# A change to a kernel

A Trainium2 kernel in Tile for eight cores. Each change is traced through the code before it is run; then its result is given, and at the end why.

## The inputs

From the reference program:

~~~python
D_MODEL = 1024
BATCH = 1
SEQ = 1024
DEPTH = 2
N_MIXERS = 4
DN_ALPHA = (2.0 * DEPTH) ** 0.25
DN_BETA = (8.0 * DEPTH) ** -0.25
LN_EPS = 1e-5
GDN_HEADS = 8
GDN_DK = D_MODEL // GDN_HEADS
GDN_DV = D_MODEL // GDN_HEADS
GDN_CONV = 4
GDN_CHUNK = 64
RET_HEADS = 4
RET_DK = D_MODEL // RET_HEADS
RET_DV = 2 * D_MODEL // RET_HEADS
RET_CHUNK = 128
RET_ROPE_BASE = 10000.0
GMLP_CHUNK = 128
GMLP_WIDTH = 2 * D_MODEL
GMLP_GROUPS = 8
SB_HEADS = 16
SB_DH = D_MODEL // SB_HEADS
SB_BLOCK = 128
FFN_HIDDEN = ((8 * D_MODEL // 3 + 255) // 256) * 256
FFN_CONV = 3
kernel_name = 'hybrid_interleaved_gdn_ret_gmlp_sb_trunk'
F32 = jnp.float32
~~~

The reference program's inputs, by name, type and shape, before any split over the cores:

~~~text
x: bfloat16 [1, 1024, 1024]
c: bfloat16 [1, 1024]
cond_w: bfloat16 [1024, 1024]
cond_b: bfloat16 [1024]
ada_w: bfloat16 [2, 1024, 6144]
ada_b: bfloat16 [2, 6144]
ln_g: bfloat16 [2, 2, 1024]
ln_b: bfloat16 [2, 2, 1024]
ffn_up: bfloat16 [2, 1024, 5632]
ffn_conv_w: bfloat16 [2, 3, 2816]
ffn_conv_b: bfloat16 [2, 2816]
ffn_down: bfloat16 [2, 2816, 1024]
gdn_w_in: bfloat16 [1024, 4112]
gdn_conv_w: bfloat16 [4, 3072]
gdn_a_log: bfloat16 [8]
gdn_dt_bias: bfloat16 [8]
gdn_norm_w: bfloat16 [128]
gdn_w_out: bfloat16 [1024, 1024]
ret_w_in: bfloat16 [1024, 6144]
ret_w_out: bfloat16 [2048, 1024]
gmlp_w_in: bfloat16 [1024, 4096]
gmlp_ln_g: bfloat16 [2048]
gmlp_ln_b: bfloat16 [2048]
gmlp_w_s: bfloat16 [8, 128, 128]
gmlp_b_s: bfloat16 [8, 128]
gmlp_w_out: bfloat16 [2048, 1024]
sb_w_in: bfloat16 [1024, 3072]
sb_w_out: bfloat16 [1024, 1024]
~~~

## The kernel

This version passes the check below. Parts that the changes do not touch are left out, as marked.

~~~python
import math
from contextlib import ExitStack
import ml_dtypes
import numpy as np
import concourse.bass as bass
from concourse import mybir
BF = mybir.dt.bfloat16
F32 = mybir.dt.float32
AF = mybir.ActivationFunctionType
OP = mybir.AluOpType
AX = mybir.AxisListType
GROUPS = [list(range(8))]
# ... lines 13 to 32 left out
def _lvmasks():
# ... lines 34 to 36 left out
    for lv in range(1, 7):
        s = 1 << lv
        out.append(-1.0 * (((i // s) % 2 == 1) & (i // (2 * s) == c // s)))
    return np.stack(out, 1)
def _rope():
# ... lines 42 to 46 left out
    for h in range(4):
# ... lines 48 to 50 left out
        tabs.append(np.stack([c * up, s * up, c * dn, s * dn], 1))
    return np.stack(tabs, 0)
def kernel(tc, ins, outs):
    nc = tc.nc
    V, S, P = nc.vector, nc.scalar, nc.gpsimd
# ... lines 56 to 62 left out
    def after(dma, trig):
        tc.add_manual_dep(
            dma.ins,
            trig.ins.name,
# ... lines 67 to 77 left out
    def act_set(name):
        f = S.preload_act_table_set(name)
# ... lines 80 to 82 left out
    def ACT(*a, **k):
        r = S.activation(*a, **k)
        if tab_state["fence"] is not None:
            nosync(r, tab_state["fence"])
        tab_state["used"].append(r)
# ... lines 88 to 110 left out
    with ExitStack() as st:
# ... lines 112 to 149 left out
        P.memset(half[:], -0.5)
        P.memset(phalf[:], 0.5)
        P.memset(vf[:], 0.0)
# ... lines 153 to 157 left out
        wu = pool.tile([128, 8, 2, 352], BF, name="wu", tag="wu", bufs=1)
        pend = []
        def later(out_ap, in_ap):
            pend.append((out_ap, in_ap))
        def feed(trig, n):
            for o, i in pend[:n]:
                after(nc.sync.dma_start(out=o, in_=i), trig)
            del pend[:n]
# ... lines 166 to 170 left out
        def load_wu(l):
            t = wu if l == 0 else pool.tile([128, 8, 2, 352], BF, name="wu", tag="wu", bufs=1)
# ... lines 173 to 177 left out
        def load_wd(l, t):
            dn = ins["ffn_down"][l].rearrange("(r c) n -> c r n", r=8)
            return load_w16(dn[t * 128:t * 128 + (128 if t < 2 else 96)], f"wd{l}{t}")
# ... lines 181 to 186 left out
        def outproj(pairs, py=None, part=(0, 1)):
            if py is None:
                py = ps("py", tag="L")
            a0, a1 = (len(pairs) * part[0]) , (len(pairs) * part[1])
            for i in range(int(round(a0)), int(round(a1))):
                a, w = pairs[i]
                for c in range(8):
                    T.matmul(py[:, c * 64:(c + 1) * 64], lhsT=w[:, c * 128:(c + 1) * 128], rhs=a, start=(i == 0 and c == 0), stop=(i == len(pairs) - 1 and c == 7))
            return py
        def ln_a(py, h, gi):
            py = py[:].rearrange("p (c t) -> p c t", c=8)
            tsq = pool.tile([128, 8, 2, 64], BF, name="tsq", tag="tsq", bufs=2)
            yg = pool.tile([128, 8, 64], F32, name="yg", tag="yg", bufs=1)
            for c4 in range(2):
                cs = slice(c4 * 4, c4 * 4 + 4)
                V.tensor_mul(yg[:, cs], py[:, cs], gcolT[:, gi, cs].unsqueeze(2).to_broadcast([128, 4, 64]))
                V.scalar_tensor_tensor(tsq[:, cs, 0, :], xaT[h][:, cs], ALPHA, yg[:, cs], OP.mult, OP.add)
                S.activation(tsq[:, cs, 1, :], tsq[:, cs, 0, :], AF.Square)
            return tsq
        def ln_b(tsq):
            pst = ps("pst", tag="st")
            for c in range(8):
                T.matmul(pst[:, 0:128], lhsT=meanw[:], rhs=tsq[:, c], start=(c == 0), stop=(c == 7))
            return pst
        def ln_rstd(pst):
            var = pool.tile([128, 64], F32, name="var", tag="var", bufs=2)
            rst = pool.tile([128, 64], F32, name="rst", tag="rst", bufs=2)
            S.activation(var[:], pst[:, 0:64], AF.Square)
            V.tensor_sub(var[:], pst[:, 64:128], var[:])
            ACT(rst[:], var[:], AF.Ln, bias=epst[:, 0:1])
            ACT(rst[:], rst[:], AF.Exp, scale=-0.5)
            return pst[:, 0:64], rst
        def ln_c(tsq, pst, h, gi, stage):
# ... lines 220 to 222 left out
            with tc.collective(replica_groups=GROUPS, shared_outs=[hflat[h][:]], sems=4) as cc:
                mean, rst = ln_rstd(pst)
# ... lines 225 to 228 left out
                for q in range(4):
# ... lines 230 to 234 left out
                    S.activation(mine[:, k, :], xn[:, k, :], AF.Identity, scale=affA[:, stage, k:k + 1], bias=affB[:, stage, k:k + 1])
                    incs.append(cc.remote_dma_broadcast_einops(
                        hT[h][:, :, ks, :].rearrange("p r k t -> p r (k t)"), mine[:, ks, :].rearrange("p k t -> p (k t)"), remote_sem=cc.sems[q], repeat="R p f -> S p R f"))
# ... lines 238 to 243 left out
        def ffn_mm(wu, h, t, ks=range(8), pgu=None):
            w = 128 if t < 2 else 96
            if pgu is None:
                pgu = [ps("pf") for g in range(2)]
            for k in ks:
                for g in range(2):
                    T.matmul(pgu[g][0:w, :], lhsT=wu[:, k, g, t * 128:t * 128 + w], rhs=rhs_(h, k), start=(k == 0), stop=(k == 7))
            return pgu
        def ffn_act(l, fp, pgu, h, t, tails):
# ... lines 253 to 259 left out
            S.copy(gr[0:w, 2:514], pgu[0][0:w, :])
# ... lines 261 to 272 left out
            V.tensor_mul(cc_[0:w, :], pgu[1][0:w, :], cc_[0:w, :])
# ... lines 274 to 282 left out
        def ffn_send(cc, i, rcs, act, h, t):
            w = 128 if t < 2 else 96
            incs = cc.remote_dma_broadcast_einops(rcs[h, t][0:w], act[0:w], remote_sem=cc.sems[i], rearrange="R p S f -> S p R f")
            cc.wait_inc(cc.sems[i], incs, acquire=[rcs[h, t][0:w]])
            return cc.last_trigger
        def ffn_pairs(h, rcs, wd):
            return [(rcs[h, t][0:w, r, :], wd[t][0:w, r, :]) for t, w in ((0, 128), (1, 128), (2, 96)) for r in range(8)]
        fp = st.enter_context(tc.sbuf_pool(name="ffn", bufs=1, reuse_waits="tile"))
        with tc.sbuf_pool(name="gdn", bufs=1) as gp:
# ... lines 292 to 300 left out
            cw = gp.tile([128, 8, 128], BF, name="cw", tag="sq")
# ... lines 302 to 352 left out
            trig0 = gather(rec[:, :, 0:16], part[:, 0:16], "R p f -> S p R f")
# ... lines 354 to 376 left out
            wgo = load_w16(ins["gdn_w_out"].rearrange("(k p) n -> p k n", p=128), "wgo")
            load_wu(0)
            feed(trig0, 8)
# ... lines 380 to 387 left out
            def x_ev(hf, kp, px):
                for k2 in range(2):
# ... lines 390 to 392 left out
                    else:
                        S.activation(hG[hf][:, k, :], px[:, k2 * 512:k2 * 512 + 512], AF.Identity, scale=affA[:, 0, k:k + 1], bias=mod[:, k:k + 1])
# ... lines 395 to 410 left out
            def u_proj(g, hf, eng):
                box = {}
                def unit(k):
                    if k == 0:
                        if hf == 0:
                            raws[g] = gp.tile([128, 1028], BF, name=f"raw{g}")
                            P.memset(raws[g][:, 0:3], 0.0)
                            qkv[g] = gp.tile([128, 1024], BF, name=f"qkv{g}")
                        box["p"] = ps("pr")
                    T.matmul(box["p"][:], lhsT=wg[:, g, k, :], rhs=hG[hf][:, k, :], start=(k == 0), stop=(k == 7))
                    if k == 7:
                        eng(raws[g][:, 3 + hf * 512:515 + hf * 512], box["p"][:])
                return [lambda k=k: unit(k) for k in range(8)]
            diag = gp.tile([128, 12, 128], BF, name="diag")
            def u_conv(g, hf, log=False):
                box = {}
                def unit(j):
                    if j == 0:
                        box["p"] = ps("pc")
                    pc = box["p"]
                    T.matmul(pc[:], lhsT=diag[:, g * 4 + j, :], rhs=raws[g][:, hf * 512 + j:hf * 512 + j + 512], start=(j == 0), stop=(j == 3))
                    if j == 3:
                        th = gp.tile([128, 512], F32, name="th", tag="th", bufs=2)
                        o = qkv[g][:, hf * 512:hf * 512 + 512]
                        if log:
                            ACT(th[:], pc[:], AF.Exp, scale=-2.0)
                            V.tensor_scalar(th[:], th[:], 1e30, 1.0, OP.min, OP.add)
                            ACT(th[:], th[:], AF.Ln)
                            ACT(th[:], th[:], AF.Exp, scale=-1.0)
                            V.scalar_tensor_tensor(o, th[:], 2.0, pc[:], OP.mult, OP.mult)
                        else:
                            ACT(th[:], pc[:], AF.Tanh)
                            V.scalar_tensor_tensor(o, th[:], 1.0, pc[:], OP.add, OP.mult)
                return [lambda j=j: unit(j) for j in range(4)]
            def run(us):
                for u in us:
                    u()
            queue = []
            def F(n):
                for _ in range(min(n, len(queue))):
# ... lines 451 to 458 stand in the diff
                        for k in range(8):
                            T.matmul(pz[:, n2 * 130:n2 * 130 + 130], lhsT=tok_(n, k), rhs=wz[:, k, :], start=(k == 0), stop=(k == 7))
                    n0 = 4 * hf + 2 * h2
                    pz3 = pz[:, 0:260].rearrange("p (n c) -> p n c", n=2)
                    V.tensor_copy(ab[:, n0:n0 + 2, :], pz3[:, :, 128:130])
                    S.copy(zs[:, n0:n0 + 2, :], pz3[:, :, 0:128])
            def zsilu(hf):
                z4 = zs[:, 4 * hf:4 * hf + 4, :]
                th = gp.tile([128, 512], F32, name="th", tag="th", bufs=2)
                ACT(th[:].rearrange("p (n d) -> p n d", n=4), z4, AF.Tanh, scale=0.5)
                V.scalar_tensor_tensor(z4, th[:].rearrange("p (n d) -> p n d", n=4), 1.0, z4, OP.add, OP.mult)
                P.tensor_mul(z4, z4, nwh[:].unsqueeze(1).to_broadcast([128, 4, 128]))
            def bc4(a, hf):
                return a[:, 4 * hf:4 * hf + 4].unsqueeze(2).to_broadcast([128, 4, 128])
            av, nv, eb1, sp, g_ = small("av"), small("nv"), small("eb1"), small("sp"), small("g_")
            ngc, gls, egl, ekd, egc, nk = small("ngc"), small("gls"), small("egl"), small("ekd"), small("egc"), small("nk")
            sn, den = small("sn"), small("den")
            ssq, rms, ssqq = small("ssq"), small("rms"), small("ssqq")
            ghl = gp.tile([128, 2, 8], BF, name="ghl")
            rgs = {}
            def decay_a(hf):
                h = slice(4 * hf, 4 * hf + 4)
                V.tensor_scalar_add(av[:, h], ab[:, h, 0], dtb[:])
                S.activation(nv[:, h], av[:, h], AF.Abs)
                ACT(nv[:, h], nv[:, h], AF.Exp, scale=-1.0)
                ACT(nv[:, h], nv[:, h], AF.Ln, bias=1.0)
                ACT(eb1[:, h], ab[:, h, 1], AF.Exp, scale=-1.0)
# ... lines 486 to 493 left out
            def decay_b(hf):
                h = slice(4 * hf, 4 * hf + 4)
                pgc = ps("pgc", tag="L")
                for i in range(2):
                    T.matmul(pgc[:, 0:4], lhsT=msk[:, 0, :], rhs=ghl[:, i, h], start=(i == 0), stop=(i == 1))
                for i in range(2):
                    T.matmul(pgc[:, 8:12], lhsT=onesb, rhs=ghl[:, i, h], start=(i == 0), stop=(i == 1))
                V.tensor_scalar_mul(ngc[:, h], pgc[:, 0:4], -1.0)
                V.tensor_copy(gls[:, h], pgc[:, 8:12])
                p2 = ps("pgb2")
                for i in range(2):
                    T.matmul(p2[:], lhsT=onesb, rhs=rgs[hf][i][:], start=(i == 0), stop=False)
                T.matmul(p2[:], lhsT=ident, rhs=msk[:, 3, :].unsqueeze(1).to_broadcast([128, 4, 128]), start=False, stop=True)
                for n in range(hf * 4, hf * 4 + 4):
                    ACT(emi[:, n, :], p2[:, (n % 4) * 128:(n % 4) * 128 + 128], AF.Exp, bias=ngc[:, n:n + 1])
            egbs = {}
            def decay_c(hf):
                h = slice(4 * hf, 4 * hf + 4)
                p1 = ps("pgb")
                for i in range(2):
                    T.matmul(p1[:], lhsT=onesb, rhs=rgs[hf][i][:], start=(i == 0), stop=(i == 1))
                ACT(egc[:, h], ngc[:, h], AF.Exp, scale=-1.0)
                ACT(egl[:, h], gls[:, h], AF.Exp)
                V.tensor_add(ekd[:, h], gls[:, h], ngc[:, h])
                ACT(ekd[:, h], ekd[:, h], AF.Exp)
                egbs[hf] = gp.tile([128, 512], BF, name="egb", tag="egb", bufs=2)
                ACT(egbs[hf][:], p1[:], AF.Exp)
                V.tensor_scalar_mul(egc[:, h], egc[:, h], -1.0)
# ... lines 522 to 524 left out
            def gram(hf):
# ... lines 526 to 539 left out
                P.tensor_tensor(nk[:, h], den[:, h], phalf[:, 0:4], OP.pow)
                for n in range(4 * hf, 4 * hf + 4):
                    V.scalar_tensor_tensor(AT[:, n, :], pa[:, (n % 4) * 128:(n % 4) * 128 + 128], sn[:, n:n + 1], emi[:, n, :], OP.mult, OP.mult)
            def inv_a(hf):
                am = gp.tile([128, 4, 128], BF, name="am", tag="am", bufs=1)
                V.tensor_mul(am[:], AT[:, hf * 4:hf * 4 + 4, :], msk[:, 2, :].unsqueeze(1).to_broadcast([128, 4, 128]))
                tt = gp.tile([128, 512], BF, name=f"TT{hf}")
                V.tensor_sub(tt[:].rearrange("p (n d) -> p n d", n=4), ib, am[:])
                TT[hf] = tt
                return am
            def inv_b(hf, am):
                tm = gp.tile([128, 512], BF, name=f"Tm{hf}")
                pt0 = ps("pt0", BF, 1024)
                for n in range(4):
                    T.transpose(pt0[:, n * 128:(n + 1) * 128], am[:, n, :], ident)
                V.tensor_sub(tm[:].rearrange("p (n d) -> p n d", n=4), ib, pt0[:, 0:512].rearrange("p (n d) -> p n d", n=4))
                Tm[hf] = tm
# ... lines 557 to 559 left out
            def inv_u(hf, lv):
                s = 1 << lv
                U = gp.tile([128, 512], BF, name="U", tag="U", bufs=3)
                V.memset(U[:], 0.0)
                pu = ps("pu")
                for n in range(4):
                    T.matmul(pu[:, n * 64:(n + 1) * 64], lhsT=AT[:, hf * 4 + n, :], rhs=sel(Tm[hf][:], 0, s, n), start=True, stop=True)
                V.tensor_mul(
                    U[:].rearrange("p (n m two s) -> p n m two s", n=4, two=2, s=s)[:, :, :, 0, :],
                    pu[:, 0:256].rearrange("p (n m s) -> p n m s", n=4, s=s),
                    lvm[:, lv - 1, :].rearrange("p (m s) -> p m s", s=s).unsqueeze(1).to_broadcast([128, 4, 64 // s, s]),
                )
                return U
            def inv_t(hf, lv, U):
                s = 1 << lv
                if lv < 6:
                    pt1 = ps("pt1")
                    for n in range(4):
                        T.matmul(pt1[:, n * 64:(n + 1) * 64], lhsT=TT[hf][:, n * 128:(n + 1) * 128], rhs=sel(U[:], 0, s, n), start=True, stop=True)
                    tsel = sel(Tm[hf][:], 0, s)
                    V.tensor_add(tsel, tsel, pt1[:, 0:256].rearrange("p (m s) -> p m s", s=s))
                pt2 = ps("pt2")
                for n in range(4):
                    T.matmul(pt2[:, n * 64:(n + 1) * 64], lhsT=U[:, n * 128:(n + 1) * 128], rhs=sel(TT[hf][:], 1, s, n), start=True, stop=False)
                    T.matmul(pt2[:, n * 64:(n + 1) * 64], lhsT=ident, rhs=sel(TT[hf][:], 1, s, n), start=False, stop=True)
                S.copy(sel(TT[hf][:], 1, s), pt2[:, 0:256].rearrange("p (m s) -> p m s", s=s))
            kp_ = gp.tile([128, 8, 128], BF, name="kp")
            xaT = [pool.tile([128, 8, 64], BF, name="xaT", tag=f"xaT{h}", bufs=2) for h in range(2)]
            nwh = gp.tile([128, 128], BF, name="nwh")
            def f_k(hf):
                h = slice(4 * hf, 4 * hf + 4)
                pk = ps("pk", BF, 1024)
                for n in range(4):
                    T.transpose(pk[:, n * 128:(n + 1) * 128], qkv[1][:, (4 * hf + n) * 128:(4 * hf + n + 1) * 128], ident)
                kt = gp.tile([128, 4, 128], BF, name="kt", tag="kt", bufs=1)
                S.copy(kt[:], pk[:, 0:512].rearrange("p (n d) -> p n d", n=4))
                P.tensor_mul(kxbv[:, h, 0:128], kt[:], bc4(egc, hf))
                P.tensor_mul(kp_[:, h], kt[:], bc4(ekd, hf))
            def f_v(hf):
                h = slice(4 * hf, 4 * hf + 4)
                pk = ps("pvt", BF, 1024)
                for n in range(4):
                    T.transpose(pk[:, n * 128:(n + 1) * 128], qkv[2][:, (4 * hf + n) * 128:(4 * hf + n + 1) * 128], ident)
                V.tensor_mul(kxbv[:, h, 128:256], pk[:, 0:512].rearrange("p (n d) -> p n d", n=4), bc4(nk, hf))
            def f_q1(hf):
                h = slice(4 * hf, 4 * hf + 4)
# ... lines 606 to 612 stand in the diff
                    T.matmul(pb[:, (n % 4) * 128:(n % 4) * 128 + 128], lhsT=kT[:, n * 128:(n + 1) * 128], rhs=qT[:, n * 128:(n + 1) * 128], start=True, stop=True)
                V.tensor_mul(PT[:, h, :], pb[:].rearrange("p (n d) -> p n d", n=4), emi[:, h, :])
                return sq
            def f_q2(hf, sq):
                h = slice(4 * hf, 4 * hf + 4)
                pq = ps("pq")
                for n in range(4):
                    T.matmul(pq[:, n:n + 1], lhsT=sq[:, n * 128:(n + 1) * 128], rhs=onesb[:, 0:1], start=True, stop=True)
                V.tensor_scalar(ssqq[:, h], pq[:, 0:4], 1e-6, 1.28e-4, OP.add, OP.mult)
            def f_x():
                pk = ps("pxr", BF, 1024)
                for k in range(8):
                    T.transpose(pk[:, k * 128:(k + 1) * 128], xres[:, k * 128:(k + 1) * 128], ident)
                for h in range(2):
                    S.copy(xaT[h][:], pk[:].rearrange("p (n h d) -> p n h d", n=8, h=2)[:, :, h, :])
            def f_vec():
                pv3 = ps("pv3", BF)
                T.transpose(pv3[:, 0:64], vb[:], ident[0:64, 0:64])
                for t in range(3):
                    w = 128 if t < 2 else 96
                    T.transpose(pv3[0:w, 128 + t * 16:144 + t * 16], vf[:, t * 128:t * 128 + w], ident[0:16, 0:16])
                V.tensor_copy(vcol[:], pv3[:, 0:64])
                V.tensor_copy(fcol[:, 0:2], pv3[:, 128:160].rearrange("p (t c) -> p t c", t=2))
                V.tensor_copy(fcol[0:96, 2], pv3[0:96, 160:176])
            hold = {}
            mvs = {}
            def mv(q):
                pm2 = ps("pm2")
                matvecs(q, pm2, 0)
                V.tensor_copy(part[:, 16 * q:16 * q + 16], pm2[:, 0:16])
            def mv_send():
                mvs["trig"] = gather(rec[:, :, 16:96], part[:, 16:96], "R p f -> S p R f")
            def ops_a(hf):
                for h2 in (2 * hf, 2 * hf + 1):
                    pw = ps("pw")
                    for n in (2 * h2, 2 * h2 + 1):
                        T.matmul(pw[:, (n % 2) * 256:(n % 2) * 256 + 256], lhsT=TT[n // 4][:, (n % 4) * 128:(n % 4) * 128 + 128], rhs=kxbv[:, n, :], start=True, stop=True)
                    for n in (2 * h2, 2 * h2 + 1):
                        pws = pw[:, (n % 2) * 256:(n % 2) * 256 + 256]
                        if n % 2 == 0:
                            V.tensor_scalar_mul(wv[:, n, :], pws, sn[:, n:n + 1])
                        else:
                            S.mul(wv[:, n, :], pws, sn[:, n:n + 1])
            def ops_x(hf):
# ... lines 657 to 659 left out
                S.copy(XT[:, hf * 4:hf * 4 + 4, :], px2[:].rearrange("p (n d) -> p n d", n=4))
# ... lines 661 to 666 left out
            ga = [gp.tile([128, 8, 64], BF, name=f"ga{h}") for h in range(2)]
            oss = gp.tile([128, 4, 128], BF, name="oss", bufs=1)
            Sbs = []
            def chain(n, Sf):
# ... lines 671 to 675 left out
                Sf2 = gp.tile([128, 128], F32, name="Sf", tag="Sf", bufs=2)
# ... lines 677 to 679 left out
                else:
                    V.scalar_tensor_tensor(Sb[:], Sf[:], egl[:, n:n + 1], pc_, OP.mult, OP.add)
                    V.scalar_tensor_tensor(Sf2[:], Sf[:], egl[:, n:n + 1], pc_, OP.mult, OP.add)
                Sbs.append(Sb)
                return Sf2
            def post_a(h):
# ... lines 686 to 693 left out
                S.activation(sqo[:], po[:], AF.Square)
                V.tensor_reduce(ssq[:, b:b + 4], sqo[:].rearrange("p (n d) -> p n d", n=4), AX.X, OP.add)
                V.scalar_tensor_tensor(rms[:, b:b + 4], ssq[:, b:b + 4], 1.0 / 128, ssqq[:, b:b + 4], OP.mult, OP.add)
                if h == 0:
                    P.tensor_tensor(rms[:, b:b + 4], rms[:, b:b + 4], half[:, 0:4], OP.pow)
                else:
                    ACT(rms[:, b:b + 4], rms[:, b:b + 4], AF.Ln)
                    ACT(rms[:, b:b + 4], rms[:, b:b + 4], AF.Exp, scale=-0.5)
                for m in range(b, b + 4):
                    cm = slice((m % 4) * 128, (m % 4) * 128 + 128)
                    V.scalar_tensor_tensor(oss[:, m % 4, :], po[:, cm], rms[:, m:m + 1], zs[:, m, :], OP.mult, OP.mult)
            def post_b(h):
                pg2 = ps("pg2", BF, 1024)
                for m in range(4):
                    T.transpose(pg2[:, m * 128:m * 128 + 128], oss[:, m, :], ident)
                S.copy(go[h][:].rearrange("p s t -> p (s t)"), pg2[:, 0:512])
                return a2a(ga[h][:], go[h][:], "R p S f -> S p R f")
            def mods():
                V.tensor_reduce(mod[:, 16:96], rec[:, :, 16:96].rearrange("p r f -> p f r"), AX.X, OP.add)
                V.tensor_add(mod[:, 16:96], mod[:, 16:96], vac[:, 16:96])
                for i in range(4):
                    c0 = (16, 40, 64, 88)[i]
                    V.tensor_scalar_add(gcolT[:, i, :], mod[:, c0:c0 + 8], 1.0)
                for stg, (lnrow, shc) in {1: (0, 24), 2: (1, 48), 3: (2, 72)}.items():
                    gcol = vcol[:, lnrow * 8:lnrow * 8 + 8]
                    bcol = vcol[:, 32 + lnrow * 8:32 + lnrow * 8 + 8]
                    sc = gp.tile([128, 8], F32, name="sc1p", tag="sc1p", bufs=2)
                    V.tensor_scalar_add(sc[:], mod[:, shc + 8:shc + 16], 1.0)
                    V.tensor_mul(affA[:, stg, :], gcol, sc[:])
                    V.tensor_mul(affB[:, stg, :], bcol, sc[:])
# ... lines 724 to 730 stand in the diff
            V.tensor_copy(dcol[:], pv2[:, 0:12])
            for m in (4, 5, 6, 7, 8, 9, 10, 11, 0, 1, 2, 3):
                P.tensor_scalar(diag[:, m, :], ident, dcol[:, m:m + 1], 0.5, OP.mult, OP.mult)
            run(u_proj(1, 0, S.copy))
            pxs = [x_tr(1, kp) for kp in range(2)]
            run(u_conv(1, 0, log=True))
            decay_b(0)
            for kp in range(2):
                x_ev(1, kp, pxs[kp])
            pxs = [x_tr(1, kp) for kp in range(2, 4)]
            scr = wbig.tile([128, 8192], BF, name="scr", tag="w")
            kxbv = scr[:, 0:2048].rearrange("p (n d) -> p n d", n=8)
            PT = scr[:, 7168:8192].rearrange("p (n d) -> p n d", n=8)
            qg = scr[:, 6144:7168]
# ... lines 745 to 763 stand in the diff
                inv_t(0, lv, U)
# ... lines 765 to 827 stand in the diff
            wr = ins["ret_w_in"].rearrange("(k p) n -> p k n", p=128)
            wqk = rw.tile([128, 8, 2, 256], BF, name="wqk")
            wvg = rw.tile([128, 8, 2, 256], BF, name="wvg")
            tab = rw.tile([128, 4, 1024], BF, name="tab")
            if True:
                for g in range(2):
                    later(wqk[:, :, g, :], wr[:, :, bass.ds(hp * 256 + g * 1024, 256)])
                for g in range(2):
                    later(wvg[:, :, g, :], wr[:, :, bass.ds(pid * 256 + 2048 + g * 2048, 256)])
                for g in range(2):
                    later(tab[:, 2 * g:2 * g + 2, :], roped[bass.ds(hp, 1)].rearrange("o p f t -> p (o f) t")[:, 2 * g:2 * g + 2, :])
                wro = [load_w16(ins["ret_w_out"].rearrange("(k p) n -> p k n", p=128)[:, 0:8], "wro0")]
                pgu = ffn_mm(wu, 0, 2)
                acts[0, 2] = ffn_act(0, fp, pgu, 0, 2, tails)
                hts = [(0, 0), (0, 1), (0, 2), (1, 0), (1, 1), (1, 2)]
                with ffn_coll(rcs, hts) as cc:
                    for i, (h, t) in enumerate(hts):
                        if h == 1:
                            pgu = ffn_mm(wu, h, t)
                            acts[h, t] = ffn_act(0, fp, pgu, h, t, tails)
                        feed(ffn_send(cc, i, rcs, acts[h, t], h, t), (2, 2, 2, 2, 2, 0)[i])
                py0 = outproj(ffn_pairs(0, rcs, wd))
                tsq0 = ln_a(py0, 0, 1)
                py1 = outproj(ffn_pairs(1, rcs, wd), None, (0, 2 / 3))
                pst = ln_b(tsq0)
                outproj(ffn_pairs(1, rcs, wd), py1, (2 / 3, 1))
                trig = ln_c(tsq0, pst, 0, 1, 2)
                tsq1 = ln_a(py1, 1, 1)
            with tc.sbuf_pool(name="ret", bufs=1, reuse_waits="tile") as rp_:
# ... lines 857 to 860 left out
                def new_mo(h):
                    mo[h] = [rp_.tile([128, 8, 2, 64], BF, name=f"mo{h}{g}", tag=f"mo{g}", bufs=1) for g in range(2)]
                mr = [[rp_.tile([128, 8, 2, 64], BF, name=f"mr{h}{g}") for g in range(2)] for h in range(2)]
                def ret_qk(h, g):
# ... lines 865 to 870 left out
                    for d in range(2):
                        ev_ = S.copy(raws[d][:], pr2[d][:])
                    feed(ev_, 2)
# ... lines 874 to 880 left out
                def ret_vp(h, d):
# ... lines 882 to 885 left out
                    feed(S.copy(vT[:], pv_[:]), 1)
# ... lines 887 to 892 left out
                def ret_g(h, d):
                    pg_ = ps("pg_")
                    for k in range(8):
                        T.matmul(pg_[:], lhsT=wvg[:, k, 1, d * 128:d * 128 + 128], rhs=rhs_(h, k), start=(k == 0), stop=(k == 7))
                    return pg_
                def ret_ga(h, d, pg_):
                    e_ = rp_.tile([128, 512], F32, name="ge", tag="ge", bufs=2)
                    ACT(e_[:], pg_[:], AF.Exp, scale=-1.0)
                    V.tensor_scalar(e_[:], e_[:], 1e30, 1.0, OP.min, OP.add)
                    ACT(e_[:], e_[:], AF.Ln)
                    ACT(e_[:], e_[:], AF.Exp, scale=-1.0)
                    V.tensor_mul(mo[h][1][:, :, d, :], e_[:].rearrange("p (s t) -> p s t", s=8), pg_[:].rearrange("p (s t) -> p s t", s=8))
                def ret_coll(h, g, n):
                    src = mo[h][g][:].rearrange("p s d t -> p s (d t)")
                    feed(a2a(mr[h][g][:].rearrange("p s d t -> p s (d t)"), src, "R p S f -> S p R f"), n)
                def ret_scores(h):
                    sts = []
                    for j in range(4 * h + 4):
# ... lines 911 to 913 left out
                        pst = ps("psc")
                        for d in range(2):
                            T.matmul(pst[:, 0:w], lhsT=kr[d][:, j * 128:(j + 1) * 128], rhs=qr[d][:, i0:i0 + w], start=(d == 0), stop=(d == 1))
                        if j >= 4 * h:
                            V.tensor_mul(stl[:, 0:128], pst[:, 0:128], msk[:, 0, :])
                            if w > 128:
                                S.copy(stl[:, 128:w], pst[:, 128:w])
                        else:
                            (S.copy if j % 2 else V.tensor_copy)(stl[:], pst[:])
                        sts.append((stl, w))
                    return sts
                def ret_o(h, sts):
                    for d in range(2):
# ... lines 927 to 929 left out
                        (V.tensor_copy if d else S.copy)(mo[h][0][:, :, d, :], po[:].rearrange("p (s t) -> p s t", s=8))
                def std_sq(h):
                    ro = mr[h][0][:].rearrange("p s d t -> p (s d) t")
                    sq = rp_.tile([128, 16, 64], BF, name="rsq", tag="rsq", bufs=1)
                    for u in range(2):
                        S.activation(sq[:, 8 * u:8 * u + 8], ro[:, 8 * u:8 * u + 8], AF.Square)
                    return sq
                def std_stat(h, sq):
                    ro = mr[h][0][:].rearrange("p s d t -> p (s d) t")
                    pst = ps("pstr", tag="st")
                    p4 = pst[:].rearrange("p (a h t) -> p a h t", a=2, h=4)
                    for a, src in ((0, ro), (1, sq)):
                        for hd in range(4):
                            for c in range(4):
                                T.matmul(p4[:, a, hd, :], lhsT=meanr[:], rhs=src[:, 4 * hd + c, :], start=(c == 0), stop=(c == 3))
                    return p4
                def std_fin(h, p4):
# ... lines 947 to 950 left out
                    S.activation(var[:], p4[:, 0], AF.Square)
                    V.tensor_sub(var[:], p4[:, 1], var[:])
# ... lines 953 to 955 left out
                    for u in range(4):
                        cs = slice(4 * u, 4 * u + 4)
                        V.tensor_sub(xh[:, cs], ro[:, cs], p4[:, 0, u].unsqueeze(1).to_broadcast([128, 4, 64]))
                        V.tensor_mul(xh[:, cs], xh[:, cs], rst[:, u].unsqueeze(1).to_broadcast([128, 4, 64]))
                        V.tensor_mul(xh[:, cs], xh[:, cs], rgt[:, cs])
                    return [(xh[:, k, :], wro[k // 8][:, k % 8, :]) for k in range(16)]
                new_mo(0)
                ret_qk(0, 0)
                pst = ln_b(tsq1)
                ret_qk(0, 1)
                trig = ln_c(tsq1, pst, 1, 1, 2)
                wro.append(load_w16(ins["ret_w_out"].rearrange("(k p) n -> p k n", p=128)[:, 8:16], "wro1"))
                wu1 = load_wu(1)
                wd = [load_wd(1, t) for t in range(2)]
                feed(trig, 2)
                v0 = ret_vp(0, 0)
                v1 = ret_vp(0, 1)
                ret_vt(0, 0, v0)
                s0 = ret_scores(0)
                ret_ga(0, 0, ret_g(0, 0))
                ret_vt(0, 1, v1)
                ret_ga(0, 1, ret_g(0, 1))
                ret_o(0, s0)
                ret_coll(0, 1, 1)
                ret_coll(0, 0, 2)
                ret_qk(1, 0)
# ... lines 982 to 1019 stand in the diff
                pgu = ffn_mm(wu1, 0, 2)
                acts[0, 2] = ffn_act(1, fp, pgu, 0, 2, tails)
        with tc.sbuf_pool(name="fin", bufs=1, reuse_waits="tile") as lp:
            with ffn_coll(rcs, hts) as cc:
                for i, (h, t) in enumerate(hts):
                    if h == 1:
                        pgu = ffn_mm(wu1, h, t)
                        acts[h, t] = ffn_act(1, fp, pgu, h, t, tails)
                    feed(ffn_send(cc, i, rcs, acts[h, t], h, t), (2, 2, 2, 2, 2, 9)[i])
            def fin(tsq, pst, h):
                yT = lp.tile([128, 8, 64], BF, name=f"yT{h}")
                yo = lp.tile([64, 1024], BF, name=f"yo{h}")
                ev = lp.tile([64, 8, 1024], BF, name=f"ev{h}")
                with tc.collective(replica_groups=GROUPS, shared_outs=[ev[:]], sems=2) as cc:
                    mean, rst = ln_rstd(pst)
                    incs = []
                    pt = ps("ptf", BF, 1024)
                    for u in range(2):
                        cs = slice(4 * u, 4 * u + 4)
                        V.tensor_sub(yT[:, cs], tsq[:, cs, 0, :], mean.unsqueeze(1).to_broadcast([128, 4, 64]))
                    for q in range(2):
                        ks = slice(4 * q, 4 * q + 4)
                        V.tensor_mul(yT[:, ks], yT[:, ks], rst[:].unsqueeze(1).to_broadcast([128, 4, 64]))
                        for k in range(4 * q, 4 * q + 4):
                            if k % 2 == 0:
                                V.tensor_scalar(yT[:, k, :], yT[:, k, :], vcol[:, 24 + k:25 + k], vcol[:, 56 + k:57 + k], OP.mult, OP.add)
                            else:
                                S.activation(yT[:, k, :], yT[:, k, :], AF.Identity, scale=vcol[:, 24 + k:25 + k], bias=vcol[:, 56 + k:57 + k])
                            T.transpose(pt[0:64, k * 128:(k + 1) * 128], yT[:, k, :], ident)
                        sl = slice(q * 512, q * 512 + 512)
                        (S.copy if q else V.tensor_copy)(yo[:, sl], pt[0:64, sl])
                        incs.append(cc.remote_dma_broadcast_einops(ev[:, :, sl], yo[:, sl], remote_sem=cc.sems[q], repeat="R p f -> S p R f"))
# ... lines 1052 to 1056 left out
            py0 = outproj(ffn_pairs(0, rcs, wd))
            tsq0 = ln_a(py0, 0, 3)
            py1 = outproj(ffn_pairs(1, rcs, wd), None, (0, 2 / 3))
            pst = ln_b(tsq0)
            outproj(ffn_pairs(1, rcs, wd), py1, (2 / 3, 1))
            fin(tsq0, pst, 0)
            tsq1 = ln_a(py1, 1, 3)
            pst = ln_b(tsq1)
            fin(tsq1, pst, 1)
~~~

## The check

Each version is built for the chip and then run in the instruction-level simulator with its race detector on. The run must end, and the outputs must be finite and agree with the reference within bounds. A version can fail by a data race, a semaphore race, a deadlock, NaN or inf, wrong values, a read of memory that it has not written, or a refusal by the build. The simulator fills memory that was never written with NaN and refuses most reads of bytes that still belong to an earlier tile. Tile gives a tile its slot at its first write; tiles of one tag take their slots in the order in which the code first writes them, while other ready work may be reordered; a deadlock over slots is found when the kernel is built.

## Change 1, to the kernel above

~~~diff
--- before.py
+++ after.py
@@ -451,8 +451,8 @@
                     queue.pop(0)()
             ab = gp.tile([128, 8, 2], F32, name="ab")
             zs = gp.tile([128, 8, 128], BF, name="zs")
-            def zab(hf):
-                for h2 in range(2):
+            def zab(hf, h2):
+                if True:
                     pz = ps("pz")
                     for n2 in range(2):
                         n = 4 * hf + 2 * h2 + n2
@@ -606,7 +606,7 @@
                 hh = slice(512 * hf, 512 * hf + 512)
                 qT, kT = qkv[0], qkv[1]
                 sq = gp.tile([128, 512], BF, name="sq", tag="sq", bufs=1)
-                P.tensor_mul(sq[:], qT[:, hh], qT[:, hh])
+                S.activation(sq[:], qT[:, hh], AF.Square)
                 V.tensor_mul(qg[:, hh], qT[:, hh], egbs[hf][:])
                 pb = ps("pb")
                 for n in range(hf * 4, hf * 4 + 4):
@@ -724,7 +724,8 @@
                     V.tensor_add(affB[:, stg, :], affB[:, stg, :], mod[:, shc:shc + 8])
                 V.tensor_copy(lnG[:], vcol[:, 0:32])
                 V.tensor_copy(lnH[:], vcol[:, 32:64])
-            zab(0)
+            for h2 in range(2):
+                zab(0, h2)
             decay_a(0)
             pv2 = ps("pv2", BF)
             T.transpose(pv2[:, 0:12], vg[:], ident[0:12, 0:12])
@@ -745,19 +746,22 @@
             wv = scr[:, 2048:4096].rearrange("p (n d) -> p n d", n=8)
             XT = scr[:, 4096:5120].rearrange("p (n d) -> p n d", n=8)
             QT = scr[:, 5120:6144].rearrange("p (n d) -> p n d", n=8)
-            run(u_proj(2, 0, S.copy))
+            queue += u_proj(2, 0, S.copy)
+            F(6)
             gram(0)
             for kp in range(2):
                 x_ev(1, kp + 2, pxs[kp])
             am = inv_a(0)
-            zab(1)
+            F(2)
             decay_c(0)
+            zab(1, 0)
             inv_b(0, am)
+            zab(1, 1)
             decay_a(1)
             act_set("exp_and_others")
             P.tensor_scalar(nwh[:], nw[:], 0.5, 1.0, OP.mult, OP.mult)
-            queue += u_conv(2, 0) + [lambda: f_k(0)] + u_proj(0, 0, S.copy) + [lambda: f_v(0)] + u_conv(0, 0)
-            queue += u_proj(1, 1, S.copy) + [lambda: hold.update(sq=f_q1(0))] + u_conv(1, 1) + [lambda: f_q2(0, hold["sq"])]
+            queue += u_conv(2, 0) + [lambda: f_k(0)] + u_proj(1, 1, S.copy) + [lambda: f_v(0)] + [lambda q=q: mv(q) for q in range(1, 4)] + u_conv(1, 1)
+            queue += [lambda q=q: mv(q) for q in range(4, 6)] + [mv_send, lambda: decay_b(1), lambda: decay_c(1), lambda: (gram(1), hold.update(am=inv_a(1)))] + u_proj(0, 0, S.copy) + [lambda: f_k(1), lambda: inv_b(1, hold["am"])]
             for lv in range(1, 7):
                 U = inv_u(0, lv)
                 F(3)
@@ -765,63 +769,66 @@
                 F(3 if lv < 6 else 2)
                 if lv == 2:
                     zsilu(0)
+                    zsilu(1)
+            wd = [load_wd(0, t) for t in range(2)]
             F(len(queue))
+            feed(mvs["trig"], 6)
             ops_a(0)
-            queue += [lambda q=q: mv(q) for q in range(1, 6)] + [mv_send]
-            queue += u_proj(2, 1, S.copy) + u_conv(2, 1) + [lambda: f_k(1)] + u_proj(0, 1, S.copy) + [lambda: f_v(1)] + u_conv(0, 1) + [lambda: hold.update(sq=f_q1(1))]
-            queue += [f_vec, f_x, lambda: f_q2(1, hold["sq"])]
-            decay_b(1)
+            U = inv_u(1, 1)
             Sf = chain(0, None)
+            run(u_conv(0, 0))
+            inv_t(1, 1, U)
             ops_x(0)
-            gram(1)
+            queue += [lambda: hold.update(sq=f_q1(0))] + u_proj(2, 1, S.copy) + [lambda: f_q2(0, hold["sq"])]
+            F(1)
+            U = inv_u(1, 2)
+            Sf = chain(1, Sf)
             F(2)
-            Sf = chain(1, Sf)
             ops_q(0)
-            am = inv_a(1)
-            F(4)
+            inv_t(1, 2, U)
             Sf = chain(2, Sf)
+            F(2)
+            U = inv_u(1, 3)
+            F(2)
+            post_a(0)
+            inv_t(1, 3, U)
+            queue += u_conv(2, 1) + u_proj(0, 1, S.copy) + [lambda: f_v(1)] + u_conv(0, 1) + [f_vec, f_x, lambda: hold.update(sq=f_q1(1)), lambda: f_q2(1, hold["sq"])]
             F(3)
-            post_a(0)
-            wd = [load_wd(0, t) for t in range(3)]
-            feed(mvs["trig"], 4)
-            inv_b(1, am)
-            decay_c(1)
-            zsilu(1)
-            for lv in range(1, 7):
+            for lv in range(4, 7):
                 U = inv_u(1, lv)
                 F(3)
-                if lv == 3:
-                    feed(post_b(0), 2)
+                if lv == 5:
+                    feed(post_b(0), 0)
                 inv_t(1, lv, U)
                 F(3)
+            ops_a(1)
             F(len(queue))
             act_set("natural_log_exp_and_others")
-            ops_a(1)
-            mods()
-            py0 = outproj([(ga[0][:, k, :], wgo[:, k, :]) for k in range(8)])
-            tsq0 = ln_a(py0, 0, 0)
             ops_x(1)
             Sf = chain(3, Sf)
             ops_q(1)
             Sf = chain(4, Sf)
+            mods()
+            py0 = outproj([(ga[0][:, k, :], wgo[:, k, :]) for k in range(8)])
+            Sf = chain(5, Sf)
+            Sf = chain(6, Sf)
+            tsq0 = ln_a(py0, 0, 0)
+            post_a(1)
             pst = ln_b(tsq0)
             feed(ln_c(tsq0, pst, 0, 0, 1), 2)
-            Sf = chain(5, Sf)
-            Sf = chain(6, Sf)
-            post_a(1)
             rcs = ffn_rc(fp)
             tails = {}
             acts = {}
+            feed(post_b(1), 0)
             pgu = ffn_mm(wu, 0, 0)
-            feed(post_b(1), 2)
             acts[0, 0] = ffn_act(0, fp, pgu, 0, 0, tails)
-            pgu = ffn_mm(wu, 0, 1, range(2))
             py1 = outproj([(ga[1][:, k, :], wgo[:, k, :]) for k in range(8)])
             tsq1 = ln_a(py1, 1, 0)
-            ffn_mm(wu, 0, 1, range(2, 7), pgu)
+            pgu = ffn_mm(wu, 0, 1, range(6))
             pst = ln_b(tsq1)
-            ffn_mm(wu, 0, 1, range(7, 8), pgu)
-            feed(ln_c(tsq1, pst, 1, 0, 1), 2)
+            ffn_mm(wu, 0, 1, range(6, 8), pgu)
+            wd.append(load_wd(0, 2))
+            feed(ln_c(tsq1, pst, 1, 0, 1), 4)
             acts[0, 1] = ffn_act(0, fp, pgu, 0, 1, tails)
         hp = pid // 2
         with tc.sbuf_pool(name="retw", bufs=1, reuse_waits="tile") as rw:
@@ -982,38 +989,35 @@
                 ret_qk(1, 1)
                 sq0 = std_sq(0)
                 p4 = std_stat(0, sq0)
+                pgs = [ret_g(1, 0), ret_g(1, 1)]
+                op0 = std_fin(0, p4)
+                new_mo(1)
+                for d in range(2):
+                    ret_ga(1, d, pgs[d])
                 v0 = ret_vp(1, 0)
-                op0 = std_fin(0, p4)
+                ret_coll(1, 1, 1)
                 v1 = ret_vp(1, 1)
                 ret_vt(1, 0, v0)
                 s1 = ret_scores(1)
-                new_mo(1)
                 ret_vt(1, 1, v1)
                 ret_o(1, s1)
-                ret_coll(1, 0, 2)
+                ret_coll(1, 0, 1)
                 py0 = outproj(op0)
                 tsq0 = ln_a(py0, 0, 2)
-                pgs = [ret_g(1, 0)]
+                sq1 = std_sq(1)
                 pst = ln_b(tsq0)
-                pgs.append(ret_g(1, 1))
                 trig = ln_c(tsq0, pst, 0, 2, 3)
-                for d in range(2):
-                    ret_ga(1, d, pgs[d])
-                ret_coll(1, 1, 1)
-                sq1 = std_sq(1)
                 p4 = std_stat(1, sq1)
                 op1 = std_fin(1, p4)
                 wd.append(load_wd(1, 2))
                 rcs = ffn_rc(fp)
                 tails = {}
                 acts = {}
-                pgu = ffn_mm(wu1, 0, 0)
-                act_first = pgu
                 py1 = outproj(op1)
                 tsq1 = ln_a(py1, 1, 2)
-                pgu1 = ffn_mm(wu1, 0, 1, range(4))
+                act_first = ffn_mm(wu1, 0, 0)
                 pst = ln_b(tsq1)
-                ffn_mm(wu1, 0, 1, range(4, 8), pgu1)
+                pgu1 = ffn_mm(wu1, 0, 1)
                 trig = ln_c(tsq1, pst, 1, 2, 3)
                 acts[0, 0] = ffn_act(1, fp, act_first, 0, 0, tails)
                 acts[0, 1] = ffn_act(1, fp, pgu1, 0, 1, tails)
~~~

### Trace

1. Hunks in diff order.
 - `zab(hf, h2)`: one `h2` per call; PSUM `pz`, writes `ab`, `zs`.
 - `f_q1`: the `sq` square moves from GpSimd to ScalarE.
 - `zab(0, h2)` is called for h2 = 0, 1.
 - `u_proj(2, 0)` goes through `queue` with `F(6)` and `F(2)`; `zab(1, ·)` is split around `inv_b(0, am)`.
 - The first queue is rebuilt: `mv`, `mv_send`, `decay_b(1)`, `decay_c(1)`, `gram(1)`, `inv_a(1)`, `f_k(1)`, `inv_b(1)` enter; `f_q1(0)`, `f_q2(0)`, `u_conv(0, 0)` leave.
 - `zsilu(1)` moves to lv 2; `wd` is loaded as two tiles, the third later; feed counts change.
 - Half-1 inverse levels 1 to 3 interleave with `chain(0..2)`; a second queue holds `f_q1(0)`, `u_proj(2, 1)`, `f_q2(0)`; `post_a(0)` moves.
 - `ops_a(1)`, `mods`, `py0`, chains 5 and 6, `post_a(1)`, `post_b(1)` and the FFN start are reordered.
 - Retention tail: `ret_g`, `ret_ga`, `new_mo(1)`, `ret_coll`, `std_sq(1)` and `ffn_mm(wu1, …)` are reordered.

2. `zab`: with `if True:` the body is the old loop body. n0 = 4·hf + 2·h2 gives 0, 2 for half 0 and 4, 6 for half 1, so `ab` and `zs` receive all eight columns. `decay_a(1)` follows `zab(1, 1)`, and `zsilu(1)` at lv 2 comes after both.

3. `S.activation(sq[:], qT[:, hh], AF.Square)`: SBUF bf16 in and out, legal on ScalarE. Is the table set a problem? The kernel issues Square through plain `S.activation` under both sets elsewhere (`ln_a` and `post_a` among them); the Trainium skill's ScalarE page says cheap functions are filler in every set and lists square in the 1-ULP budget beside relu and identity, though it does not name square as filler. No fault is visible.

4. `queue += u_proj(2, 0, S.copy)` has 8 units; `F(6)` and `F(2)` pop 8, taking `queue` as empty beforehand (`queue = []` is the only earlier printed touch). `raws[2]` half 0 is evacuated at k == 7, before `u_conv(2, 0)` is even queued.

5. First rebuilt queue: `u_conv(2,0)` 1–4, `f_k(0)` 5, `u_proj(1,1)` 6–13, `f_v(0)` 14, `mv` 15–17, `u_conv(1,1)` 18–21, `mv` 22–23, `mv_send` 24, `decay_b(1)` 25, `decay_c(1)` 26, `gram(1)`/`inv_a(1)` 27, `u_proj(0,0)` 28–35, `f_k(1)` 36, `inv_b(1)` 37. The lv loop pops 6 for each of lv 1 to 5 and 5 for lv 6, 35 in all; `F(len(queue))` pops the last two.
 - `gram(1)` needs `qkv[1]` half 1 (21) and `emi` half 1 (25): both are before 27. `gram(0)` already ran without `qkv[0]`.
 - `f_k(1)` needs `egc` and `ekd` half 1, written at 26.
 - `hold["am"]` is set at 27 and looked up when unit 37 runs, since the lambda is evaluated late.
 - `mvs["trig"]` is set at 24, ahead of `feed(mvs["trig"], 6)`.
 `egb` has `bufs=2` for halves 0 and 1, so the earlier `decay_c(1)` finds its own slot.

6. Does `am` with `bufs=1` collide? `inv_b(0, am)` reads the first `am` before the lv loop, and `inv_a(1)` comes at unit 27. The old tile's readers precede the new first write.

7. Table sets: between `act_set("exp_and_others")` and the natural-log set the printed `ACT` calls are Tanh (`u_conv`, `zsilu`) and Exp (`decay_b`, `decay_c`). `decay_a(1)` with Ln is before, and `post_a(1)` with Ln after. No call lands in the wrong set.

8. Second queue. It is empty after `F(len(queue))`. `run(u_conv(0, 0))` gives `qkv[0]` half 0, then
 `queue += [lambda: hold.update(sq=f_q1(0))] + u_proj(2, 1, S.copy) + [lambda: f_q2(0, hold["sq"])]`
 adds 1 + 8 + 1 = 10 units, with `f_q2(0)` as the tenth. Pops in order:
 - `F(1)`: unit 1, `f_q1(0)`.
 - `F(2)` after `chain(1, Sf)`: units 2–3.
 - `F(2)` after `chain(2, Sf)`: units 4–5.
 - `F(2)` after `inv_u(1, 3)`: units 6–7.
 - `post_a(0)` is traced here, with seven units popped.
 Remaining: two units of `u_proj(2, 1)` (k = 6, 7) and `f_q2(0)`.

9. Does `post_a(0)` need what `f_q2(0)` writes? The printed line is
 `V.scalar_tensor_tensor(rms[:, b:b + 4], ssq[:, b:b + 4], 1.0 / 128, ssqq[:, b:b + 4], OP.mult, OP.add)`.
 The definition of `b` is left out, but `oss[:, m % 4, :]`, `zs[:, m, :]` and one call per half fit b = 4·h, so h = 0 reads `ssqq[:, 0:4]`. The only printed writer of `ssqq` is in `f_q2`: `V.tensor_scalar(ssqq[:, h], pq[:, 0:4], 1e-6, 1.28e-4, OP.add, OP.mult)`, which for half 0 writes columns 0:4. In the earlier version `f_q2(0)` was the last unit of the first queue and was drained before `ops_a(0)`, ahead of `post_a(0)`.

10. Could another line close it? `ssqq` is made by `small("ssqq")`, whose body is not printed; no printed memset touches it. `f_q2(1)` is later still, so `ssqq` has no write at all before this read. Could an unseen line pop the queue? Three more pops would be needed; `inv_u` and `inv_t` are printed and contain none. Parts of `chain`, `ops_q` and `post_a` are left out, and no printed line suggests a call to `F` there. Dependences are recorded from the traced order, so a writer traced after the reader becomes a write-after-read successor and cannot be hoisted ahead of it. The next `F(3)`, after `inv_t(1, 3, U)`, pops units 8, 9 and 10: `f_q2(0)` runs one group too late. The read meets bytes that were never written.

11. Other half-1 places. Behind `post_a(0)` stand 3 + 4 + 8 + 1 + 4 + 4 = 24 units, with `f_v(1)` the 16th. `F(3)` plus three levels at 6 pops 21 before `ops_a(1)`, so `kxbv` half 1 is ready. `post_a(1)` follows `F(len(queue))`, so `ssqq[:, 4:8]` is written for it. `mods` follows `f_vec`.

12. Feeds: the body of `load_w16` is left out. The old feeds from `mvs["trig"]` on, 4+2+2+2+2, and the new ones, 6+0+2+0+4, both total 12. In the retention tail one piece fewer is fed, and the closing 2,2,2,2,2,9 takes the rest before `outproj`. The number of `wbig` slots is not printed.

13. Retention tail: `new_mo(1)` now precedes `ret_ga(1, d, …)`, which writes `mo[1][1]`; `ret_coll(1, 1, 1)` follows those writes, and `ret_coll(1, 0, 1)` follows `ret_o(1, s1)`. `std_sq(1)` comes after that collective, and `op1` before `outproj(op1)`. No missing producer shows.

14. Weighing: the table, slot and feed questions leave no certain fault. Step 9 is certain on every schedule, because the traced order itself puts the consumer of `ssqq[:, 0:4]` before its only writer. The resulting NaN in `rms` would reach `oss` and the outputs, but the unwritten read is met first. The forecast is a failure by reading memory that was never written.

Verdict before the run: it reads memory that it has not written, or goes out of bounds (chance of passing: 4 in 100).

### Result

The version read memory that it had not written, or went out of bounds.

~~~text
concourse.bass_interp.WorkerFailure: Worker process crashed during simulation: 1 (exit code 1), 2 (exit code 1), 3 (exit code 1), 4 (exit code 1), 5 (exit code 1), 6 (exit code 1), 7 (exit code 1), 8 (exit code 1)
Worker 1 raised RuntimeError: Attempt to read data for sbuf tensor ssqq_355 (id: 71) accessed memory that's uninitialized
(The other workers' errors are in this exception's `raised`, and on stderr.)
~~~

## Trying a fix

Steps 8 to 10 already found it: the message's sbuf tensor `ssqq_355` is the tile of `small("ssqq")`, and its uninitialized bytes are, by step 9's likely reading of `b`, columns 0:4 that `post_a(0)` reads before unit 10, `f_q2(0)`. A repair can pop units 8 to 10 before `post_a(0)`.

~~~diff
--- before.py
+++ after.py
@@ -790,5 +790,5 @@
             F(2)
             U = inv_u(1, 3)
-            F(2)
+            F(5)
             post_a(0)
             inv_t(1, 3, U)
~~~

The pops before `post_a(0)` become 1 + 2 + 2 + 5 = 10, so `f_q2(0)` is traced first and the `pr` tile is closed. The next queue has 4 + 8 + 1 + 4 + 4 = 21 units, and 3 + 3·6 = 21 pops empty it before `ops_a(1)`, with `f_v(1)` the 13th. No tile is added. The remaining risk is a hidden second fault, in the slots of `wbig` or PSUM or in the reordered retention tail. Chance of passing: 86 in 100.

The patched version passed the check.

The run confirms that three more pops before `post_a(0)` remove the read of unwritten bytes and that the units so shifted pass the simulator; the patched version was not run on a chip. The patch cures the fault. It gives up the spread of k = 6 and 7 of `u_proj(2, 1)` behind `inv_t(1, 3, U)`, and later units come three pops earlier. Queueing `f_q2(0)` right behind `f_q1(0)` is another place to mend, not run here.

## Why change 1 failed

Tile records dependences in the order in which the code is traced, so a writer traced after its reader cannot supply it. Before the change, `f_q2(0)` closed the first queue, which was drained ahead of `ops_a(0)` and `post_a(0)`. A chip (not run) would be harmed too: `rms` would be formed from whatever bytes lay there.

The trace in hindsight. The forecast was right. Steps 8 and 9 decided it, and the recount agrees. Step 9 inferred b = 4·h from a left-out definition; the result needs only that the bytes of `ssqq` that were read were unwritten, which the message confirms. Step 10 assumed that the unseen parts of `chain`, `ops_q` and `post_a` hold no call to `F` and that `small` does not fill `ssqq`; the message bears out that nothing wrote those bytes first. Steps 3 and 12 left doubts over the table set of Square and the `wbig` slots, and steps 6, 7, 11 and 13 found no fault in `am`, the other table calls, the half-1 units and the retention tail. The patched version keeps those lines, though it pops the half-1 units of step 11 three places earlier, and its pass settles them for the simulator. The trace named no second fault, and the run showed none.

To carry over. When work is moved between a hand-popped queue and straight-line code, count the pops up to each direct call and check that the unit writing each of its operands has already been popped.
